# A change to a kernel

A Trainium2 kernel in Tile. Each change is traced through the code before it is run; then its result is given, and at the end why.

## The inputs

From the reference program:

~~~python
D_MODEL = 1024
BATCH = 1
SEQ = 512
DEPTH = 1
GRID_W = 64
CTX_LEN = 256
HEAD_DIM = 64
ATTN_HEADS = 8
ATTN_KV_HEADS = 2
GQA_GROUP = ATTN_HEADS // ATTN_KV_HEADS
RET_HEADS = 8
ATTN_WIDTH = ATTN_HEADS * HEAD_DIM
KV_WIDTH = ATTN_KV_HEADS * HEAD_DIM
RET_WIDTH = RET_HEADS * HEAD_DIM
MIX_WIDTH = ATTN_WIDTH + RET_WIDTH
IN_PROJ_WIDTH = ATTN_WIDTH + 2 * KV_WIDTH + 4 * RET_WIDTH
SPLITS = (ATTN_WIDTH, ATTN_WIDTH + KV_WIDTH, ATTN_WIDTH + 2 * KV_WIDTH,
          ATTN_WIDTH + 2 * KV_WIDTH + RET_WIDTH, ATTN_WIDTH + 2 * KV_WIDTH + 2 * RET_WIDTH,
          ATTN_WIDTH + 2 * KV_WIDTH + 3 * RET_WIDTH)
FFN_HIDDEN = -(-8 * D_MODEL // (3 * 256)) * 256
N_MOD = 6
QBLOCK = 128
RET_CHUNK = 128
ROPE_BASE = 10000.0
ATTN_SCALE = HEAD_DIM ** -0.5
EPS = 1e-6
N_MIXERS = 2
N_HY_LAYERS = (DEPTH + N_MIXERS - 1) // N_MIXERS
N_ML_LAYERS = DEPTH // N_MIXERS
SHORT_W = 3
HY_EMB_BANDS = 16
HY_EMB_DIM = 1 + 2 * HY_EMB_BANDS
HY_FILTER_WIDTH = 64
ML_HEADS = 4
def setup_inputs(seed=0):
    out = dict(first_inputs(seed))
    for name, value in second_inputs(seed + 1).items():
        if name != "x":
            out[name + "_2"] = value
    return out
def setup_inputs(seed=0):
    import zlib
    import numpy as np
    out = dict(_drawn_inputs(seed))
    spreads = {}
    factors = {'g_post_mix': 3.685,
     'g_pre_ffn': 2.929,
     'g_post_ffn': 3.753,
     'q_norm_g': 8.0,
     'k_norm_g': 8.0,
     'mod_b_2': 3.708,
     'norm_g_2': 8.0,
     'final_g_2': 19.845,
     'hy_b_in_2': 8.0,
     'hy_sc_b_2': 8.0,
     'hy_f_b1_2': 8.0,
     'hy_f_b2_2': 8.0,
     'hy_f_b3_2': 7.363,
     'hy_freq_2': 8.0,
     'hy_b_out_2': 200.0,
     'ffn_conv_b_2': 58.98}
    for name, (base, spread) in spreads.items():
        noise = np.random.default_rng([zlib.crc32(name.encode()), seed]).standard_normal(out[name].shape)
        drawn = base * np.exp(spread * noise) if base else spread * noise
        out[name] = jnp.asarray(drawn.astype(out[name].dtype))
    for name, factor in factors.items():
        out[name] = (out[name] * factor).astype(out[name].dtype)
    return out
~~~

## The kernel

This version passes the check below. Parts that the changes do not touch are left out, as marked.

~~~python
import math
from contextlib import ExitStack
import numpy as np
import concourse.bass as bass
from concourse import mybir
from concourse.masks import make_identity
F32 = mybir.dt.float32
F32R = mybir.dt.float32r
AF = mybir.ActivationFunctionType
ALU = mybir.AluOpType
AX = mybir.AxisListType
PSUM = bass.MemoryType.PSUM
DRAM = bass.MemoryType.DRAM
D = 1024
N = 512
NCTX = 256
KD = 8
FH = 2816
EPS = 1e-6
C1 = 6.28125
C2 = 2.0 * math.pi - C1
MAGIC = 12582912.0
PI_LO = 3.1415925
# ... lines 24 to 27 left out
def build(ctx, tc, d):
    nc = tc.nc
    V, A, G, PE = nc.vector, nc.scalar, nc.gpsimd, nc.tensor
    uid = [0]
    def nm(s):
        uid[0] += 1
        return f"{s}_{uid[0]}"
    const = ctx.enter_context(tc.tile_pool(name="const", bufs=1))
    tmp = ctx.enter_context(tc.tile_pool(name="tmp", bufs=2))
    dram = ctx.enter_context(tc.tile_pool(name="dram", bufs=1, space=DRAM))
    psp = ctx.enter_context(tc.tile_pool(name="psp", bufs=2, space=PSUM))
    def t4(shape, dt=F32):
        return tmp.tile(shape, dt, tag="t4", name=nm("t4"), bufs=NT4)
    def t2(shape, dt=F32):
        return tmp.tile(shape, dt, tag="t2", name=nm("t2"), bufs=NT2)
    def sm(shape, dt=F32):
        return tmp.tile(shape, dt, tag="sm", name=nm("sm"), bufs=12)
    def pa2():
        return psp.tile([128, 2, 512], F32, tag="pa", name=nm("pa"), bufs=2)
    def pb():
        return psp.tile([128, 512], F32, tag="pb", name=nm("pb"), bufs=3)
    def pg():
        return psp.tile([128, 512], F32, tag="pg", name=nm("pg"), bufs=1)
    def f(ap):
        return ap.bitcast(F32)
    def split(hi, lo, src):
        A.activation(hi, src, AF.Copy)
        V.tensor_tensor(lo, src, f(hi), op=ALU.subtract)
    def wload(view, shape, own=True):
        raw = tmp.tile(shape, F32, tag="raw", name=nm("raw"), bufs=4)
        nc.sync.dma_start(out=raw, in_=view)
        if own:
            hi = tmp.tile(shape, F32R, tag="hi", name=nm("hi"), bufs=4)
            lo = tmp.tile(shape, F32R, tag="lo", name=nm("lo"), bufs=4)
        else:
            hi, lo = t4(shape, F32R), t4(shape, F32R)
        split(hi, lo, raw)
        return hi, lo
    def mm3(ps, pairs, start=True, stop=True):
        ops = ([(a, c) for a, b, c, e in pairs] + [(a, e) for a, b, c, e in pairs]
               + [(b, c) for a, b, c, e in pairs])
        for i, (l, r) in enumerate(ops):
            PE.matmul(ps, l, r, start=start and i == 0, stop=stop and i == len(ops) - 1)
    def bcl(a, n):
        return a.rearrange("p (m o) -> p m o", o=1).to_broadcast([a.shape[0], a.shape[1], n])
    def hchunks(n):
        his, los = [], []
        for _ in range(n):
            a = t4([128, 2, 512], F32R)
            his.append(a[:, 0])
            los.append(a[:, 1])
        return his, los
    ident = const.tile([128, 128], F32, name="ident")
    make_identity(nc, ident)
    mhalf = const.tile([128, 8], F32, name="mhalf")
    G.memset(mhalf, -0.5)
    def rstd(out, ms):
        G.tensor_scalar(out, ms, 1.0, EPS, op0=ALU.mult, op1=ALU.add)
        G.tensor_tensor(out, out, mhalf[:, :out.shape[-1]], op=ALU.pow)
    tabs = {}
    def load_tabs(i0, i1):
        raws = {}
        for i in range(i0, i1):
            raws[i] = t2([128, 4, 128])
            nc.sync.dma_start(out=raws[i], in_=d["k_tab"][:, 4 * i:4 * i + 4])
        return raws
    def split_tabs(raws):
        for i, raw in raws.items():
            hl = t4([128, 2, 4, 128], F32R)
            split(hl[:, 0], hl[:, 1], raw)
            tabs[i] = hl
    def tb(i):
        return tabs[i // 4][:, 0, i % 4], tabs[i // 4][:, 1, i % 4]
    def load_tok(src, eng=None):
        t = t4([128, 1024])
        (eng or nc.sync).dma_start(out=t, in_=src)
        return t
    vrows = t2([128, 4, 128])
    nc.sync.dma_start(out=vrows, in_=d["p_rows"].rearrange("(b p) e -> p b e", p=128))
    cols = const.tile([128, 512], F32, name="cols")
# ... lines 108 to 111 left out
    def col(key, i=0, w=1):
        return cols[:, _ROWS[key] + i:_ROWS[key] + i + w]
# ... lines 114 to 116 left out
    sel12 = const.tile([12, 12, 32], F32, name="sel12")
    V.tensor_copy(sel12, ident[:12, :12].rearrange("p (a o) -> p a o", o=1).to_broadcast([12, 12, 32]))
    selr = const.tile([128, 4, 128], F32, name="selr")
    V.tensor_copy(selr, ident[:, 0:128:32].rearrange("p (a o) -> p a o", o=1).to_broadcast([128, 4, 128]))
    cm = const.tile([128, 2, 8, 32], F32, name="cm")
    V.memset(cm, 0.0)
    csl = const.tile([128, 24], F32, name="csl")
# ... lines 124 to 127 left out
    modc = const.tile([128, 2, 48], F32, name="modc")
    modcc = const.tile([128, 16], F32, name="modcc")
    mrow = {}
    def mod_round(blk, r):
        w = d["w_mod"] if blk == 0 else d["mod_w_2"]
        br = t2([12, 512])
        nc.sync.dma_start(out=br, in_=d["b_mod"] if blk == 0 else d["mod_b_2"])
        ps = pg()
        for k in range(8):
            raws = []
            for h in range(2):
                if blk + r == 0 and k >= 6:
                    raw = t4([128, 1024])
                else:
                    tag = ("raw", "hi", "lo")[k % 3] if blk + r == 0 else "raw"
                    raw = tmp.tile([128, 1024], F32, tag=tag, name=nm("raw"), bufs=4)
                nc.sync.dma_start(out=raw, in_=w[128 * k:128 * k + 128, 2048 * r + 1024 * h:2048 * r + 1024 * h + 1024])
                raws.append(raw)
            for g in range(4):
                PE.matmul(ps[32 * g:32 * g + 32], cm[:, blk, k], raws[g // 2][:, 512 * (g % 2):512 * (g % 2) + 512],
                          start=k == 0, stop=False, tile_position=(0, 32 * g))
            yield
        for g in range(4):
            PE.matmul(ps[32 * g:32 * g + 32], sel12[:, 4 * r + g], br, start=False, stop=True,
                      tile_position=(0, 32 * g))
        ms = tmp.tile([128, 512], F32, tag="ms", name=nm("ms"), bufs=4)
        V.tensor_copy(ms, ps)
        pt = pg()
        for q in range(4):
            PE.transpose(pt[:, 128 * q:128 * q + 128], ms[:, 128 * q:128 * q + 128], ident)
        src = pt.rearrange("p (q g e) -> p g q e", q=4, g=4)
        V.tensor_copy(modc[:, blk, 16 * r:16 * r + 16].rearrange("p (g q) -> p g q", g=4), src[:, :, :, 0])
        if blk == 0 and r == 0:
            V.tensor_copy(modcc.rearrange("p (g q) -> p g q", g=4), src[:, :, :, 1])
        mrow[blk, r] = ms
        yield
    def make_gate(blk, r, g0, gpost):
        dst = t4([128, 1024])
        for h in range(2):
            pg = pb()
            PE.matmul(pg, selr[:, g0 + h], mrow[blk, r], start=True, stop=True)
            o = slice(512 * h, 512 * h + 512)
            if gpost is None:
                A.activation(dst[:, o], pg, AF.Copy)
            else:
                V.tensor_tensor(dst[:, o], pg, gpost[:, o], op=ALU.mult)
        return dst
    scol = const.tile([128, 5, 8], F32, name="scol")
    def make_scale(i, sc, gk, g0=0):
        V.scalar_tensor_tensor(scol[:, i], sc, 1.0, col(gk, g0, 8), op0=ALU.add, op1=ALU.mult)
    wor = []
    def load_wor(ch2):
        t = t4([128, 2, 512])
        for h in range(2):
            src = d["hy_f_wout_2"].rearrange("k (w n) -> k w n", w=2)[:, :, 512 * ch2:512 * ch2 + 512]
            nc.sync.dma_start(out=t[64 * h:64 * h + 64], in_=src)
        wor.append(t)
    first = mod_round(0, 0)
    next(first)
    load_wor(0)
    negt = const.tile([128, 4], F32, name="negt")
    nc.sync.dma_start(out=negt, in_=d["k_negt"])
    delta = t4([128, 1024])
    nc.sync.dma_start(out=delta, in_=d["k_delta"].partition_broadcast(128))
    next(first)
    raws = load_tabs(0, 3)
    for _ in range(6):
        next(first)
    tok_in = {}
    for name, n in (("ctx", 2), ("x", 4)):
        for t in range(n):
            tok_in[name, t] = load_tok(d[name][128 * t:128 * t + 128])
    load_wor(1)
    fbt = fpar[:, 192:196]
    hcur = None
    for l in range(3):
        ps = pb()[:, 0:256]
        for h in range(2):
            p = slice(64 * h, 64 * h + 64)
            if l == 0:
                q = slice(64 * h, 64 * h + 33)
                PE.matmul(ps[p], fpar[q, 0:64], fpar[q, 196 + 256 * h:452 + 256 * h], start=True, stop=True,
                          tile_position=(64 * h, 64 * h))
            else:
                PE.matmul(ps[p], fpar[p, 64 * l:64 * l + 64], hcur[p], start=True, stop=True,
                          tile_position=(64 * h, 64 * h))
        u = t2([128, 256])
        V.tensor_scalar(u, ps, fbt[:, l:l + 1], fbt[:, 3:4], op0=ALU.add, op1=ALU.mult)
        kq = t2([128, 256])
        V.tensor_scalar(kq, u, 1.0 / (2.0 * math.pi), MAGIC, op0=ALU.mult, op1=ALU.add)
        V.tensor_scalar(kq, kq, MAGIC, None, op0=ALU.subtract)
        for cst in (C1, C2):
            V.scalar_tensor_tensor(u, kq, -cst, u, op0=ALU.mult, op1=ALU.add)
        V.tensor_scalar(u, u, PI_LO, -PI_LO, op0=ALU.min, op1=ALU.max)
        hcur = t2([128, 256])
        A.activation(hcur, u, AF.Sin)
    hst = t2([128, 512], F32R)
    hrd = t2([128, 256], F32R)
    A.activation(hrd, hcur, AF.Copy)
    for h in range(2):
        p = slice(64 * h, 64 * h + 64)
        o = slice(256 * h, 256 * h + 256)
        A.activation(hst[0:64, o], hrd[p].bitcast(F32), AF.Copy)
        V.tensor_tensor(hst[64:128, o], hcur[p], f(hrd[p]), op=ALU.subtract)
    kspec = dram.tile([128, 4, 4, 2, 256], F32, name="kspec")
    ones = const.tile([128, 32], F32, name="ones")
    V.memset(ones, 1.0)
    FC = [0, 1, 2, 3]
    FCN = {2: 4, 3: 5}
    FS = [6, 7, 8, 9]
    FSN = {2: 10, 3: 11}
    def fwd_terms(part, name):
        base, neg = (FC, FCN) if part == 0 else (FS, FSN)
        r0 = 0 if name[0] == "P" else 1
        r1 = r0 + 2
        return [(base[r0], r0), (neg[r1] if name[1:] else base[r1], r1)]
    sinv = const.tile([128, 8], F32, name="sinv")
    f_ab, f_in = {}, {}
    def filter_in(q):
        wo = t4([128, 2, 2, 256], F32R)
        split(wo[:, 0], wo[:, 1], wor[q // 2][:, :, 256 * (q % 2):256 * (q % 2) + 256])
        win_ = t4([128, 4, 256])
        for r in range(4):
            A.activation(win_[:, r], delta[:, 256 * q:256 * q + 256], AF.Exp, scale=negt[:, r:r + 1])
        f_in[q] = wo, win_
    def filter_taps(q):
        wo, win_ = f_in.pop(q)
        hvs, sas, ab, avs = [], [], [], []
        for r in range(4):
            ps = pb()
            for l in range(2):
                PE.matmul(ps, hst[:, 128 * r:128 * r + 128], wo[:, l].rearrange("p w e -> p (w e)"),
                          start=l == 0, stop=l == 1)
            hv = t2([128, 2, 256])
            V.tensor_tensor(hv, ps.rearrange("p (w e) -> p w e", w=2),
                            win_[:, r:r + 1].to_broadcast([128, 2, 256]), op=ALU.mult)
            if r == 0:
                V.memset(hv[0:1, 1], 0.0)
            hvs.append(hv)
        for r in range(4):
            sa = t2([128, 2, 256])
            for i, op in enumerate((ALU.add, ALU.subtract)):
                G.tensor_tensor(sa[:, i], hvs[r][:, 0], hvs[r][:, 1], op=op)
            sas.append(sa)
        for r in range(4):
            hl = t4([128, 2, 2, 256], F32R)
            split(hl[:, 0], hl[:, 1], sas[r])
            ab.append(hl)
        for r in range(4):
            av_ = t2([128, 512])
            A.activation(av_, hvs[r].rearrange("p w e -> p (w e)"), AF.Abs)
            avs.append(av_)
        ps = pb()
        for c in range(2):
            for n in range(8):
                PE.matmul(ps[:, 32 * c:32 * c + 32], avs[n // 2][:, 256 * (n % 2) + 128 * c:256 * (n % 2) + 128 * c + 128],
                          ones, start=n == 0, stop=n == 7)
        V.reciprocal(sinv[:, 2 * q:2 * q + 2], ps[:, 0:64:32])
        f_ab[q] = ab
    def filter_dft(q):
        ab = f_ab.pop(q)
        kb = [t4([128, 2, 2, 256]) for _ in range(2)]
        def tr(ps, part, tpart, name):
            mm3(ps, [(tb(ti)[0], tb(ti)[1], ab[r][:, 0, part], ab[r][:, 1, part]) for ti, r in fwd_terms(tpart, name)])
        for i, (pn_, qn_) in enumerate((("P", "Q"), ("P'", "Q'"))):
            ps = pa2()
            for part in range(2):
                o = slice(256 * part, 256 * part + 256)
                tr(ps[:, 0, o], part, part, pn_)
                tr(ps[:, 1, o], part, part if i == 0 else 1 - part, qn_)
            qs_ = t2([128, 512])
            if i == 0:
                A.activation(qs_, ps[:, 1], AF.Copy)
            else:
                A.activation(qs_[:, 0:256], ps[:, 1, 0:256], AF.Copy)
                A.activation(qs_[:, 256:512], ps[:, 1, 256:512], AF.Copy, scale=-1.0)
            for n, op in enumerate((ALU.add, ALU.subtract)):
                V.tensor_tensor(kb[n][:, i].rearrange("p a e -> p (a e)"), ps[:, 0], qs_, op=op)
        for n in range(2):
            nc.sync.dma_start(out=kspec[:, q, 2 * n:2 * n + 2], in_=kb[n])
    for _ in first:
        pass
    make_scale(0, modc[:, 0, 8:16], "g_pre_mix")
    make_scale(1, modcc[:, 8:16], "g_pre_mix")
    def fillers1():
        yield from mod_round(0, 1)
        yield from mod_round(0, 2)
        make_scale(2, modc[:, 0, 32:40], "g_pre_ffn")
    def fillers2():
        for r in range(3):
            yield from mod_round(1, r)
        make_scale(3, modc[:, 1, 8:16], "norm_g", 0)
        make_scale(4, modc[:, 1, 32:40], "norm_g", 8)
    filler = [fillers1(), fillers2()]
    def fill(i, n=1):
        for _ in range(n):
            next(filler[i], None)
    class NormT:
        def __init__(self, scale, bias, hi, lo):
            self.scale, self.bias, self.hi, self.lo, self.xh = scale, bias, hi, lo, {}
        def tile(self, t, src, keep=True):
            ss = sm([128, 2])
            xn = t4([128, 1024]) if keep else src
            junk = tmp.tile([128, 1024], F32, tag="junk", name=nm("junk"), bufs=1)
            A.activation(junk, src, AF.Square, scale=1.0 / 32, accum_out=ss[:, 0:1])
            rstd(ss[:, 1:2], ss[:, 0:1])
            V.tensor_scalar(xn, src, ss[:, 1:2], None, op0=ALU.mult)
            self.xh[t] = xn
        def pair(self, t):
            scale, bias = self.scale, self.bias
            o = slice(128 * (t - 1), 128 * (t - 1) + 256)
            for c0 in range(0, 8, 2):
                ps = pb()
                for c in range(c0, c0 + 2):
                    for u in range(2):
                        p0 = 256 * (c - c0) + 128 * u
                        PE.transpose(ps[:, p0:p0 + 128], self.xh[t - 1 + u][:, 128 * c:128 * c + 128], ident)
                hf = t2([128, 512])
                for c in range(c0, c0 + 2):
                    pc = ps[:, 256 * (c - c0):256 * (c - c0) + 256]
                    hc = hf[:, 256 * (c - c0):256 * (c - c0) + 256]
                    A.activation(self.hi[c][:, o], pc, AF.Identity, bias=bias[:, c:c + 1], scale=scale[:, c:c + 1])
                    V.tensor_scalar(hc, pc, scale[:, c:c + 1], bias[:, c:c + 1], op0=ALU.mult, op1=ALU.add)
                    eng = G if c0 % 4 == 2 else V
                    eng.tensor_tensor(self.lo[c][:, o], hc, f(self.hi[c][:, o]), op=ALU.subtract)
    c_hi, c_lo = [], []
    for _ in range(4):
        t = t4([128, 2, 2, 256], F32R)
        c_hi += [t[:, 0, i] for i in range(2)]
        c_lo += [t[:, 1, i] for i in range(2)]
    split_tabs(raws)
    filter_in(0)
    for q in range(5):
        if q < 3:
            filter_in(q + 1)
        if q < 4:
            filter_taps(q)
        if q > 0:
            filter_dft(q - 1)
    ntc = NormT(scol[:, 1], modcc[:, 0:8], c_hi, c_lo)
    for t in range(2):
        ntc.tile(t, tok_in["ctx", t], keep=False)
    h_hi, h_lo = hchunks(8)
    nt = NormT(scol[:, 0], modc[:, 0, 0:8], h_hi, h_lo)
    for t in range(4):
        nt.tile(t, tok_in["x", t], keep=False)
    ntc.pair(1)
    nt.pair(1)
    nt.pair(3)
    rope = t2([128, 2, 4, 64])
    nc.sync.dma_start(out=rope, in_=d["k_rope"])
    pbc = const.tile([128, 144], F32, name="pbc")
    nc.sync.dma_start(out=pbc, in_=d["p_bcast"].partition_broadcast(128))
    qkg = pbc[:, 0:128].rearrange("p (a e) -> p a e", a=2)
    ropeg = t4([128, 2, 2, 4, 64])
    for s in range(2):
        for e in range(2):
            G.tensor_tensor(ropeg[:, s, e], rope[:, e],
                            qkg[:, s].rearrange("p (o e) -> p o e", o=1).to_broadcast([128, 4, 64]), op=ALU.mult)
    rpos = const.tile([128, 4], F32, name="rpos")
    nc.sync.dma_start(out=rpos, in_=d["k_rpos"])
    lg = const.tile([128, 2, 8], F32, name="lg")
    A.activation(lg, pbc[:, 128:144].rearrange("p (a e) -> p a e", a=2), AF.Exp)
    V.tensor_scalar(lg, lg, -1.0, None, op0=ALU.mult)
    qdec = const.tile([128, 8, 2], F32, name="qdec")
    kdec = const.tile([128, 8, 2], F32, name="kdec")
    for i in range(2):
        A.activation(qdec[:, :, i], lg[:, i], AF.Exp, scale=rpos[:, i:i + 1])
        A.activation(kdec[:, :, i], lg[:, i], AF.Exp, scale=rpos[:, 2 + i:3 + i])
    V.tensor_scalar(kdec, kdec, 0.125, None, op0=ALU.mult)
    cdec = const.tile([128, 8], F32, name="cdec")
    for i in range(2):
        s = slice(64 * i, 64 * i + 64)
        A.activation(cdec[s], lg[s, i], AF.Exp, scale=128.0)
    dm = t2([128, 4, 128])
    nc.sync.dma_start(out=dm, in_=d["k_dist"])
    mask = t4([128, 8, 128])
    for h in range(8):
        mt = t2([128, 2, 128])
        for i in range(2):
            A.activation(mt[:, i], dm[:, i], AF.Exp, scale=lg[:, i, h:h + 1])
        G.tensor_tensor(mt, mt, dm[:, 2:4], op=ALU.mult)
        G.tensor_tensor(mask[:, h], mt[:, 0], mt[:, 1], op=ALU.add)
    win = d["w_in"].rearrange("(k p) n -> p k n", p=128)
    def proj(c0, w, toks):
        out = {}
        big = [pa2(), pa2()]
        for t in toks:
            out[t] = pb() if t in ("c0", "c1") else big[t // 2][:, t % 2]
        ks = 1024 // w
        for k0 in range(0, 8, ks):
            wh, wl = wload(win[:, k0:k0 + ks, c0:c0 + w], [128, ks, w])
            for t in toks:
                xh, xl, u = (c_hi, c_lo, int(t[1])) if t in ("c0", "c1") else (h_hi, h_lo, t)
                s = slice(128 * u, 128 * u + 128)
                mm3(out[t][:, :w], [(xh[k0 + k][:, s], xl[k0 + k][:, s], wh[:, k], wl[:, k]) for k in range(ks)],
                    start=k0 == 0, stop=k0 + ks == 8)
        return out
    def rope_apply(out, src, cosb, sinb, nh):
        s3 = src.rearrange("p (h e) -> p h e", h=nh)
        bc = lambda a: a.rearrange("p (o e) -> p o e", o=1).to_broadcast([128, nh, 64])
        a = t2([128, nh, 64])
        b = t2([128, nh, 64])
        V.tensor_tensor(a, s3, bc(cosb), op=ALU.mult)
        V.tensor_tensor(b, s3, bc(sinb), op=ALU.mult)
        G.tensor_tensor(out[:, :, 0:32], a[:, :, 0:32], b[:, :, 32:64], op=ALU.subtract)
        G.tensor_tensor(out[:, :, 32:64], b[:, :, 0:32], a[:, :, 32:64], op=ALU.add)
    def T4(dst, src_of, eng=None):
        pt = pb()
        for c in range(4):
            PE.transpose(pt[:, 128 * c:128 * c + 128], src_of(c), ident)
        A.activation(dst, pt.rearrange("p (c e) -> p c e", c=4), AF.Copy)
    ALLT = ["c0", "c1", 0, 1, 2, 3]
    vr = [t4([128, 2, 512]) for _ in range(2)]
    vrc = t4([128, 2, 512])
    vch = lambda k: vrc[:, int(k[1])] if k in ("c0", "c1") else vr[k // 2][:, k % 2]
    pv = proj(1792, 512, ALLT)
    for t in ALLT:
        A.activation(vch(t), pv[t], AF.Copy)
    kT = [t4([128, 4, 256]) for _ in range(2)]
    st = [t4([128, 2, 512]) for _ in range(2)]
    stn = lambda n: st[n // 2][:, n % 2]
    pk = proj(1280, 512, ["c0", "c1", 0, 3, 1, 2])
    kfb = {}
    cur = [None]
    def state_step(s, cf, cb):
        ps = pb()
        for h in range(8):
            for i, c in ((0, cf), (1, cb)):
                PE.matmul(ps[64 * i:64 * i + 64, 64 * h:64 * h + 64], kfb[c][:, h, i], vch(c)[:, 64 * h:64 * h + 64],
                          start=True, stop=True, tile_position=(0, 64 * i))
        if s == 0:
            cur[0] = t2([128, 512])
            V.tensor_copy(cur[0], ps)
            return
        dec = t2([128, 512])
        V.tensor_tensor(dec.rearrange("p (h e) -> p h e", h=8), cur[0].rearrange("p (h e) -> p h e", h=8),
                        bcl(cdec, 64), op=ALU.mult)
        if s < 4:
            cur[0] = t2([128, 512])
            V.tensor_tensor(cur[0], dec, ps, op=ALU.add)
            A.activation(stn(s - 1)[0:64], cur[0][0:64], AF.Copy)
            A.activation(stn(4 - s)[64:128], cur[0][64:128], AF.Copy)
        else:
            V.tensor_tensor(stn(3)[0:64], dec[0:64], ps[0:64], op=ALU.add)
            V.tensor_tensor(stn(0)[64:128], dec[64:128], ps[64:128], op=ALU.add)
    for ta, tb_, steps in (("c0", "c1", (0, 1)), (0, 3, (2,)), (1, 2, (3, 4))):
        for t in (ta, tb_):
            ps = pk[t]
            kfb[t] = t4([128, 8, 2, 64])
            if t in ("c0", "c1"):
                for i in range(2):
                    V.tensor_tensor(kfb[t][:, :, i], ps.rearrange("p (h e) -> p h e", h=8), bcl(kdec[:, :, i], 64), op=ALU.mult)
            else:
                kn = t2([128, 8, 64])
                rope_apply(kn, ps, rope[:, 0, t], rope[:, 1, t], 8)
                for i in range(2):
                    G.tensor_tensor(kfb[t][:, :, i], kn, bcl(kdec[:, :, i], 64), op=ALU.mult)
                T4(kT[t // 2][:, :, 128 * (t % 2):128 * (t % 2) + 128],
                   lambda c: kn[:, 2 * c:2 * c + 2].rearrange("p h e -> p (h e)"))
        for i, s in enumerate(steps):
            state_step(s, ta if i == 0 else tb_, tb_ if i == 0 else ta)
    pq = proj(768, 512, [0, 1, 2, 3])
    qn, qT, qfT = {}, {}, {}
    for t in range(4):
        qn_ = t2([128, 8, 64])
        rope_apply(qn_, pq[t], rope[:, 0, t], rope[:, 1, t], 8)
        qT[t] = t2([128, 4, 128])
        T4(qT[t], lambda c: qn_[:, 2 * c:2 * c + 2].rearrange("p h e -> p (h e)"))
# ... lines 497 to 510 left out
    def r_score(t):
        am = t4([128, 8, 128])
        for hh in range(2):
            pt = pb()
            for c in range(4):
                p0 = 64 * hh
                PE.matmul(pt[:, 128 * c:128 * c + 128], kT[t // 2][p0:p0 + 64, c, 128 * (t % 2):128 * (t % 2) + 128],
                          qT[t][p0:p0 + 64, c], start=True, stop=True)
            V.tensor_tensor(am[:, hh:8:2], pt.rearrange("p (c e) -> p c e", c=4), mask[:, hh:8:2], op=ALU.mult)
        ams[t] = am
    def r_out(t):
        po = pb()
        for h in range(8):
            s = slice(64 * h, 64 * h + 64)
            PE.matmul(po[:, s], ams[t][:, h], vr[t // 2][:, t % 2, s], start=True, stop=False)
            PE.matmul(po[:, s], qfT[t][:, h], stn(t)[:, s], start=False, stop=True)
        o3 = po.rearrange("p (h e) -> p h e", h=8)
        mu = sm([128, 3, 8])
        V.tensor_reduce(mu[:, 0], o3, axis=AX.X, op=ALU.add)
        V.tensor_scalar(mu[:, 0], mu[:, 0], 1.0 / 64, None, op0=ALU.mult)
        oc = t2([128, 8, 64])
        V.tensor_tensor(oc, o3, bcl(mu[:, 0], 64), op=ALU.subtract)
        sq = t2([128, 8, 64])
        A.activation(sq, oc, AF.Square, scale=0.125)
        V.tensor_reduce(mu[:, 1], sq, axis=AX.X, op=ALU.add)
        rstd(mu[:, 2], mu[:, 1])
        sg = sgate[t // 2][:, t % 2]
        G.tensor_tensor(oc, oc, bcl(mu[:, 2], 64), op=ALU.mult)
        V.tensor_tensor(sg, sg, oc.rearrange("p h e -> p (h e)"), op=ALU.mult)
    def r_trans(t):
        sg = sgate[t // 2][:, t % 2]
        pt = pb()
        for c in range(4):
            PE.transpose(pt[:, 128 * c:128 * c + 128], sg[:, 128 * c:128 * c + 128], ident)
        hl = rhl[t]
        p3 = pt.rearrange("p (c e) -> p c e", c=4)
        A.activation(hl[:, 0], p3, AF.Copy)
        V.tensor_tensor(hl[:, 1], p3, f(hl[:, 0]), op=ALU.subtract)
    akT = [[t4([128, 2, 384], F32R) for _ in range(2)] for _ in range(2)]
    av = [t4([128, 3, 2, 128], F32R) for _ in range(2)]
    pkv = proj(512, 256, ALLT)
    def akv(t):
        ps = pkv[ALLT[t]]
        ss = sm([128, 2, 2])
        sq = t2([128, 128])
        A.activation(sq, ps[:, 0:128], AF.Square, scale=0.125)
        V.tensor_reduce(ss[:, 0], sq.rearrange("p (h e) -> p h e", h=2), axis=AX.X, op=ALU.add)
        rstd(ss[:, 1], ss[:, 0])
        kn = t2([128, 2, 64])
        if t < 2:
            V.tensor_tensor(kn, ps[:, 0:128].rearrange("p (h e) -> p h e", h=2),
                            qkg[:, 1].rearrange("p (o e) -> p o e", o=1).to_broadcast([128, 2, 64]), op=ALU.mult)
        else:
            rope_apply(kn, ps[:, 0:128], ropeg[:, 1, 0, t - 2], ropeg[:, 1, 1, t - 2], 2)
        kf = t2([128, 2, 64])
        V.tensor_tensor(kf, kn, bcl(ss[:, 1], 64), op=ALU.mult)
        kk = t2([128, 2, 2, 2, 64], F32R)
        A.activation(kk[:, :, 0], kf.rearrange("p h (o e) -> p h o e", o=1).to_broadcast([128, 2, 2, 64]), AF.Copy)
        for i in range(2):
            V.tensor_tensor(kk[:, :, 1, i], kf, f(kk[:, :, 0, 0]), op=ALU.subtract)
        pt = pb()
        for g in range(2):
            for l in range(2):
                o = 256 * g + 128 * l
                PE.transpose(pt[:, o:o + 128], f(kk[:, g, l]).rearrange("p i e -> p (i e)"), ident)
        for g in range(2):
            A.activation(akT[g][t // 3][:, :, 128 * (t % 3):128 * (t % 3) + 128],
                         pt[:, 256 * g:256 * g + 256].rearrange("p (l e) -> p l e", l=2), AF.Copy)
        vps = ps[:, 128:256].rearrange("p (h e) -> p h e", h=2)
        va = av[t // 3][:, t % 3]
        A.activation(va[:, :, 0:64], vps, AF.Copy)
        V.tensor_tensor(va[:, :, 64:128], vps, f(va[:, :, 0:64]), op=ALU.subtract)
    r_score(0)
    r_out(0)
    r_score(1)
    for t in range(6):
        akv(t)
        if t == 1:
            r_out(1)
            r_score(2)
        if t == 3:
            r_trans(0)
            r_out(2)
            r_score(3)
        fill(0)
    aqT = [t4([128, 2, 512], F32R) for _ in range(4)]
    paq = proj(0, 512, [0, 1, 2, 3])
    def aq(t):
        ps = paq[t]
        ss = sm([128, 2, 8])
        sq = t2([128, 512])
        A.activation(sq, ps, AF.Square, scale=0.125)
        V.tensor_reduce(ss[:, 0], sq.rearrange("p (h e) -> p h e", h=8), axis=AX.X, op=ALU.add)
        rstd(ss[:, 1], ss[:, 0])
        qn_ = t2([128, 8, 64])
        rope_apply(qn_, ps, ropeg[:, 0, 0, t], ropeg[:, 0, 1, t], 8)
        qf = t2([128, 8, 64])
        V.tensor_tensor(qf, qn_, bcl(ss[:, 1], 64), op=ALU.mult)
        qs = t4([128, 8, 128], F32R)
        A.activation(qs[:, :, 0:64], qf, AF.Copy)
        V.tensor_tensor(qs[:, :, 64:128], qf, f(qs[:, :, 0:64]), op=ALU.subtract)
        for hh in range(2):
            pt = pb()
            for c in range(4):
                PE.transpose(pt[:, 128 * c:128 * c + 128], f(qs[:, 4 * hh + c]), ident)
            for c2 in range(2):
                A.activation(aqT[2 * hh + c2][:, :, 128 * t:128 * t + 128],
                             pt[:, 256 * c2:256 * c2 + 256].rearrange("p (c e) -> p c e", c=2), AF.Copy)
    aq(0)
    r_trans(1)
    r_out(3)
    aq(1)
    r_trans(2)
    aq(2)
    r_trans(3)
    aq(3)
    def rowvec(key):
        t = t4([128, 1024])
        nc.sync.dma_start(out=t, in_=d[key].partition_broadcast(128))
        return t
    m_hi, m_lo = hchunks(4)
    att = {}
    steps = [(h, qh, u) for h in range(8) for qh in range(2) for u in range(2)]
    pns, pTs = {}, {}
    def a_score(h, qh, u):
        g, t = h // 4, 2 * qh + u
        s2 = pa2()
        for kh in range(2):
            for l in range(2):
                PE.matmul(s2[:, kh, 0:384], aqT[h // 2][:, h % 2, 128 * t:128 * t + 128], akT[g][kh][:, l],
                          start=l == 0, stop=l == 1)
        mx = sm([128, 4])
        V.tensor_reduce(mx[:, 0:1], s2[:, :, 0:384], axis=AX.XY, op=ALU.max)
        V.tensor_scalar(mx[:, 1:2], mx[:, 0:1], -0.125, None, op0=ALU.mult)
        pn = t4([128, 2, 384])
        A.activation(pn, s2[:, :, 0:384], AF.Exp, bias=mx[:, 1:2], scale=0.125, accum_out=mx[:, 2:3])
        V.reciprocal(mx[:, 3:4], mx[:, 2:3])
        G.tensor_scalar(pn, pn, mx[:, 3:4], 1.0, op0=ALU.mult, op1=ALU.mult)
        pns[h, qh, u] = pn
    def a_trans(h, qh, u):
        if u == 0:
            pTs[h, qh] = [[t4([128, 3, 256], F32R) for _ in range(2)] for _ in range(2)]
        pT = pTs[h, qh]
        pn = pns.pop((h, qh, u))
        for kh in range(2):
            pt = pb()
            for c in range(3):
                PE.transpose(pt[:, 128 * c:128 * c + 128], pn[:, kh, 128 * c:128 * c + 128], ident)
            p3 = pt[:, :384].rearrange("p (c e) -> p c e", c=3)
            o = slice(128 * u, 128 * u + 128)
            A.activation(pT[kh][0][:, :, o], p3, AF.Copy)
            V.tensor_tensor(pT[kh][1][:, :, o], p3, f(pT[kh][0][:, :, o]), op=ALU.subtract)
    def a_out(h, qh):
        pT = pTs.pop((h, qh))
        if h % 2 == 0 and qh == 0:
            att[h // 2] = t2([128, 512])
        po = pb()[:, 0:256]
        n = 0
        for i in range(2):
            for kc in range(6):
                PE.matmul(po, av[kc // 3][:, kc % 3, h // 4], pT[kc // 3][i][:, kc % 3], start=n == 0, stop=n == 11)
                n += 1
        lo = t2([64, 256])
        A.activation(lo, po[64:128], AF.Copy)
        V.tensor_tensor(att[h // 2][64 * (h % 2):64 * (h % 2) + 64, 256 * qh:256 * qh + 256], po[0:64], lo, op=ALU.add)
        if h % 2 == 1 and qh == 1:
            split(m_hi[h // 2], m_lo[h // 2], att.pop(h // 2))
    LAG = 2
    for i in range(len(steps) + LAG + 1):
        if i < len(steps):
            a_score(*steps[i])
        if 0 <= i - LAG < len(steps):
            a_trans(*steps[i - LAG])
        if i - LAG - 1 >= 0 and steps[i - LAG - 1][2] == 1:
            a_out(*steps[i - LAG - 1][:2])
        if i % 2 == 1:
            fill(0)
    fill(0, 99)
    def at(a, t):
        return a(t) if callable(a) else a[:, 128 * t:128 * t + 128]
    def out_mm(ps, w, hi, lo, k0, t, nk):
        mm3(ps, [(at(hi[k0 + k], t), at(lo[k0 + k], t), w[0][:, k], w[1][:, k]) for k in range(2)],
            start=k0 == 0, stop=k0 + 2 == nk)
    def out_load(view, k, hf):
        return wload(view[:, k:k + 2, 512 * hf:512 * hf + 512], [128, 2, 512])
    def out_part(view, hi, lo, nk, n0, finish):
        for hf in range(2):
            big = pa2()
            po = [big[:, 0], big[:, 1]]
            if hf == 0:
                big = pa2()
                po += [big[:, 0], big[:, 1]]
            else:
                po += [pb(), pb()]
            for k0 in range(0, nk, 2):
                w = out_load(view, n0 + k0, hf)
                for t in range(4):
                    out_mm(po[t], w, hi, lo, k0, t, nk)
                if k0 % 4 == 2:
                    fill(1)
            for t in range(4):
                finish(t, hf, po[t])
    def out_last(view, hi, lo, nk, n0, finish):
        po = [[pb(), pb()], [pb(), pg()]]
        for p in range(2):
            if p == 1:
                for t in range(2):
                    big = pa2()
                    po.append([big[:, 0], big[:, 1]])
            for k0 in range(0, nk, 2):
                ws = [out_load(view, n0 + k0, hf) for hf in range(2)]
                for t in (2 * p, 2 * p + 1):
                    for hf in range(2):
                        out_mm(po[t][hf], ws[hf], hi, lo, k0, t, nk)
                if p == 1 and k0 in (0, 2):
                    finish(k0 // 2, po[k0 // 2])
        for t in (2, 3):
            finish(t, po[t])
    gate = make_gate(0, 1, 0, rowvec("g_post_mix"))
    xt = [load_tok(d["x"][128 * t:128 * t + 128]) for t in range(4)]
    f_hi, f_lo = hchunks(8)
    nt0 = NormT(scol[:, 2], modc[:, 0, 24:32], f_hi, f_lo)
    xsave = dram.tile([512, 1024], F32, name="xsave")
    def finish(t, po):
        ss = sm([128, 4])
        for h in range(2):
            junk = t2([128, 512])
            A.activation(junk, po[h], AF.Square, scale=1.0 / 32, accum_out=ss[:, h:h + 1])
        V.tensor_scalar(ss[:, 2:3], ss[:, 0:1], ss[:, 1:2], EPS, op0=ALU.add, op1=ALU.add)
        G.tensor_tensor(ss[:, 3:4], ss[:, 2:3], mhalf[:, 0:1], op=ALU.pow)
        for h in range(2):
            o = slice(512 * h, 512 * h + 512)
            g_ = t2([128, 512])
            V.scalar_tensor_tensor(g_, po[h], ss[:, 3:4], gate[:, o], op0=ALU.mult, op1=ALU.mult)
            V.tensor_tensor(xt[t][:, o], xt[t][:, o], g_, op=ALU.add)
        nc.sync.dma_start(out=xsave[128 * t:128 * t + 128], in_=xt[t])
        nt0.tile(t, xt[t])
        if t == 1:
            nt0.pair(1)
    out_last(d["w_out"].rearrange("(k p) n -> p k n", p=128), m_hi + r_hi, m_lo + r_lo, 8, 0, finish)
    def up_pair(view, c0, hi, lo, ps):
        for k0 in range(0, 8, 4):
            wh, wl = wload(view[:, k0:k0 + 4, c0:c0 + 256], [128, 4, 256])
            for i in range(2):
                s = slice(128 * i, 128 * i + 128)
                mm3(ps[i], [(wh[:, k, s], wl[:, k, s], hi[k0 + k], lo[k0 + k]) for k in range(4)],
                    start=k0 == 0, stop=k0 == 4)
            if k0 == 0:
                fill(1)
        return ps
    def up_first(view, cs, hi, lo, pss, mid):
        ws = [[wload(view[:, k0:k0 + 4, c0:c0 + 256], [128, 4, 256]) for k0 in (0, 4)] for c0 in cs]
        for th in range(2):
            o = slice(256 * th, 256 * th + 256)
            for w, ps in zip(ws, pss):
                for i in range(2):
                    s = slice(128 * i, 128 * i + 128)
                    mm3(ps[i][:, o], [(w[k // 4][0][:, k % 4, s], w[k // 4][1][:, k % 4, s], hi[k][:, o], lo[k][:, o])
                                      for k in range(8)])
            if th == 0:
                mid()
    def pairs_ps():
        big = pa2()
        return [big[:, 0], big[:, 1]], [pb(), pb()]
    def ffn(hi, lo, w_up, w_dn, act, part_done, start, finish, parts, mid):
        upv = w_up.rearrange("(k p) n -> p k n", p=128)
        dnv = w_dn.rearrange("(k p) n -> p k n", p=128)
        for part, (p0, p1) in enumerate(parts):
            nch = 2 * (p1 - p0)
            hh, hl = [], []
            for jp in range(p0, p1):
                a_, b_ = hchunks(2)
                hh += a_
                hl += b_
                cs = (FH + 256 * jp, 256 * jp)
                pss = pairs_ps()
                if jp == 0:
                    up_first(upv, cs, hi, lo, pss, mid)
                else:
                    for c0, ps in zip(cs, pss):
                        up_pair(upv, c0, hi, lo, ps)
                if jp == 0:
                    fill(1, 2)
                for i in range(2):
                    j = 2 * jp + i
                    act(j, pss[1][i], pss[0][i], hh[j - 2 * p0], hl[j - 2 * p0])
            if part == len(parts) - 1:
                fill(1, 99)
                start()
                out_last(dnv, hh, hl, nch, 2 * p0, finish)
            else:
                out_part(dnv, hh, hl, nch, 2 * p0, part_done)
    def act1(j, ap, bp, oh, ol):
        s = t2([128, 512])
        A.activation(s, ap, AF.Silu)
        V.tensor_tensor(s, s, bp, op=ALU.mult)
        split(oh, ol, s)
    y, un = {}, {}
    u_hi, u_lo = [], []
    nt1 = NormT(scol[:, 3], modc[:, 1, 0:8], u_hi, u_lo)
    def part1(t, hf, ps):
        if hf == 0:
            y[t] = t4([128, 1024])
        A.activation(y[t][:, 512 * hf:512 * hf + 512], ps, AF.Copy)
    def start1():
        un["gate"] = make_gate(0, 2, 2, rowvec("g_post_ffn"))
        un["x"] = [load_tok(xsave[128 * t:128 * t + 128]) for t in range(4)]
    def finish1(t, po):
        ss = sm([128, 2])
        for h in range(2):
            o = slice(512 * h, 512 * h + 512)
            V.tensor_tensor(y[t][:, o], po[h], y[t][:, o], op=ALU.add)
        junk = tmp.tile([128, 1024], F32, tag="junk", name=nm("junk"), bufs=1)
        A.activation(junk, y[t], AF.Square, scale=1.0 / 32, accum_out=ss[:, 0:1])
        rstd(ss[:, 1:2], ss[:, 0:1])
        V.scalar_tensor_tensor(y[t], y[t], ss[:, 1:2], un["gate"], op0=ALU.mult, op1=ALU.mult)
        V.tensor_tensor(y[t], un["x"][t], y[t], op=ALU.add)
        nc.sync.dma_start(out=xsave[128 * t:128 * t + 128], in_=y[t])
        nt1.tile(t, y[t])
        if t == 1:
            h, l = hchunks(8)
            u_hi.extend(h)
            u_lo.extend(l)
            nt1.pair(1)
    ffn(f_hi, f_lo, d["w_ffn_in"], d["w_ffn_out"], act1, part1, start1, finish1, PARTS1, lambda: nt0.pair(3))
    split_tabs(load_tabs(0, 6))
    hin = d["hy_w_in_2"].rearrange("(k p) n -> p k n", p=128)
    cbias = const.tile([128, 24], F32, name="cbias")
    V.tensor_tensor(cbias, col("sc_w", 24, 24), col("hy_b_in", 0, 24), op=ALU.mult)
    V.tensor_tensor(cbias, cbias, col("sc_b", 0, 24), op=ALU.add)
    def hy_conv(ps, cidx, out):
        pr = t2([128, 512])
        A.activation(pr, ps, AF.Identity, bias=col("hy_b_in", cidx))
        A.activation(out, ps, AF.Identity, bias=cbias[:, cidx:cidx + 1], scale=col("sc_w", 24 + cidx))
        V.scalar_tensor_tensor(out[:, 1:512], pr[:, 0:511], col("sc_w", cidx), out[:, 1:512], op0=ALU.mult, op1=ALU.add)
        V.scalar_tensor_tensor(out[:, 0:511], pr[:, 1:512], col("sc_w", 48 + cidx), out[:, 0:511], op0=ALU.mult, op1=ALU.add)
    z = {}
    def hy_z(cp):
        cs = (1024 + 256 * cp, 2048 + 256 * cp)
        pss = pairs_ps()
        if cp == 0:
            up_first(hin, cs, u_hi, u_lo, pss, lambda: nt1.pair(3))
        else:
            for c0, ps in zip(cs, pss):
                up_pair(hin, c0, u_hi, u_lo, ps)
        z[cp] = t4([128, 2, 512])
        for i in range(2):
            c = 2 * cp + i
            a_ = t2([128, 512])
            hy_conv(pss[0][i], 8 + c, a_)
            b_ = t2([128, 512])
            hy_conv(pss[1][i], 16 + c, b_)
            V.tensor_tensor(z[cp][:, i], a_, b_, op=ALU.mult)
    o_hi, o_lo = [], []
    def hy_x0(cp):
        big = pa2()
        p0 = up_pair(hin, 256 * cp, u_hi, u_lo, [big[:, 0], big[:, 1]])
        h, l = hchunks(2)
        for i in range(2):
            c = 2 * cp + i
            a_ = t2([128, 512])
            hy_conv(p0[i], c, a_)
            V.tensor_tensor(a_, a_, z[cp][:, i], op=ALU.mult)
            split(h[i], l[i], a_)
        o_hi.extend(h)
        o_lo.extend(l)
    IC0, IC1, IC2, IC2N, IC3, IS0N, IS1N, IS2, IS2N, IS3, IS3N, IC1N = range(12, 24)
    def hy_long(cb):
# ... lines 879 to 891 left out
        def trz(ps, name):
            for pt_ in range(2):
                mm3(ps[:, 256 * pt_:256 * pt_ + 256],
                    [(tb(ti)[0], tb(ti)[1], zT[0][:, r], zT[1][:, r]) for ti, r in fwd_terms(pt_, name)])
        Z = [t4([128, 2, 512]) for _ in range(2)]
# ... lines 897 to 913 left out
        Y = [t4([128, 2, 2, 256]) for _ in range(2)]
# ... lines 915 to 924 left out
        E = []
# ... lines 926 to 972 left out
    def finish_h(t, po):
        for h in range(2):
            o = slice(512 * h, 512 * h + 512)
            g_ = t2([128, 512])
            V.tensor_tensor(g_, po[h], gate1[:, o], op=ALU.mult)
            V.tensor_tensor(xt[t][:, o], xt[t][:, o], g_, op=ALU.add)
        nt2.tile(t, xt[t])
        if t == 1:
            nt2.pair(1)
    out_last(d["hy_w_out_2"].rearrange("(k p) n -> p k n", p=128), o_hi, o_lo, 8, 0, finish_h)
    def cw(tap, j):
        i = 22 * tap + j
        return col("conv_w", i) if i < 99 else col("conv_w2", i - 99)
    def act2(j, ap, gp, oh, ol):
        acc = t2([128, 512])
# ... lines 988 to 1004 left out
    def part2(t, hf, ps):
        o = slice(512 * hf, 512 * hf + 512)
        g_ = t2([128, 512])
        V.tensor_tensor(g_, ps, gate2[:, o], op=ALU.mult)
        G.tensor_tensor(xt[t][:, o], xt[t][:, o], g_, op=ALU.add)
    def finish2(t, po):
        for h in range(2):
            o = slice(512 * h, 512 * h + 512)
            g_ = t2([128, 512])
            V.tensor_tensor(g_, po[h], gate2[:, o], op=ALU.mult)
            V.tensor_tensor(xt[t][:, o], xt[t][:, o], g_, op=ALU.add)
        ss = sm([128, 2])
        junk = t4([128, 1024])
        A.activation(junk, xt[t], AF.Square, scale=1.0 / 32, accum_out=ss[:, 0:1])
        rstd(ss[:, 1:2], ss[:, 0:1])
        V.scalar_tensor_tensor(junk, xt[t], ss[:, 1:2], fg, op0=ALU.mult, op1=ALU.mult)
        nc.sync.dma_start(out=d["out"][128 * t:128 * t + 128], in_=junk)
    ffn(f_hi, f_lo, d["ffn_w_up_2"], d["ffn_w_down_2"], act2, part2, lambda: None, finish2, PARTS2, lambda: nt2.pair(3))
def _constants():
# ... lines 1024 to 1040 left out
    C, S = [], []
# ... lines 1042 to 1057 left out
_ROWS = {
# ... lines 1059 to 1061 left out
_SHAPES = {
# ... lines 1063 to 1094 left out
def kernel(**inputs):
    import concourse.bacc as _bacc
    import concourse.tile as _tile
    from concourse.bass_utils import run_bass_kernel_spmd as _run
    nc = _bacc.Bacc("TRN2", target_bir_lowering=False, num_devices=1)
    arrays, d = {f"in_{name}": a for name, a in _arrays(inputs).items()}, {}
    for name, a in arrays.items():
        d[name[3:]] = nc.dram_tensor(name, a.shape, mybir.dt.from_np(a.dtype), kind="ExternalInput").ap()
    d["out"] = nc.dram_tensor("out_0", (N, D), F32, kind="ExternalOutput").ap()
# ... lines 1104 to 1108 left out
~~~

## The check

Each version is built for the chip and then run in the instruction-level simulator with its race detector on. The run must end, and the outputs must be finite and agree with the reference within bounds. A version can fail by a data race, a semaphore race, a deadlock, NaN or inf, wrong values, a read of memory that it has not written, or a refusal by the build. The simulator fills memory that was never written with NaN and refuses most reads of bytes that still belong to an earlier tile. Tile gives a tile its slot at its first write; tiles of one tag take their slots in the order in which the code first writes them, while other ready work may be reordered; a deadlock over slots is found when the kernel is built.

## Change 1, to the kernel above

~~~diff
--- before.py
+++ after.py
@@ -683,9 +683,9 @@
             a_trans(*steps[i - LAG])
         if i - LAG - 1 >= 0 and steps[i - LAG - 1][2] == 1:
             a_out(*steps[i - LAG - 1][:2])
-        if i % 2 == 1:
-            fill(0)
-    fill(0, 99)
+        fill(0)
+        fill(1)
+    fill(0,99)
     def at(a, t):
         return a(t) if callable(a) else a[:, 128 * t:128 * t + 128]
     def out_mm(ps, w, hi, lo, k0, t, nk):
~~~

### Trace

1. The diff has one hunk, in the attention loop `for i in range(len(steps) + LAG + 1)`.
 - `if i % 2 == 1: fill(0)` becomes `fill(0)` on every trip.
 - A new `fill(1)` follows it on every trip, so `fillers2` (`mod_round(1, r)`) now starts inside attention.
 - `fill(0,99)` differs only in spacing.
 - Touched: PSUM tag "pg" (bufs=1), SBUF tags "raw" (bufs=4), "ms" (bufs=4) and "t2", plus `modc`, `cm`, `sel12`, `scol`.

2. Trips: `steps` has 8·2·2 = 32 entries and LAG is 2, so i runs 0 to 34. A `mod_round` yields after each of k = 0..7 and once after its tail, which is 9 calls. `fillers1` runs two rounds, `mod_round(0, 1)` (A) and `mod_round(0, 2)` (C). The `akv` loop calls `fill(0)` six times, so A has done k = 0..5 on the printed lines. Lines 497 to 510 are left out, so any call there is unknown.

3. Values: does `fillers2` read anything not yet produced? `cm[:, blk, k]` and `sel12` are written in the opening part (the writes into `cm` after its memset are left out). `w_mod` and `mod_w_2` are inputs, and `modc[:, 1, ...]` is a separate region of `modc`. `make_scale(3, modc[:, 1, 8:16], ...)` comes after all three rounds of the same generator. Nothing is read early, so this closes.

4. Operands: `fill(1)` issues the same matmuls, transposes and VectorE copies as `fill(0)`, with PSUM outputs from TensorE and PSUM reads on VectorE. The four matmuls of a k go to partitions 32g of one bank, in different quadrants, and the Trainium skill makes the zero region the bank times the quadrants written. No operand is illegal.

5. The "pg" tag: `ps = pg()` is kept live across eight yields and bufs is 1. Can two generators hold it at once? First writes in code order:
 - `ps_A`: already written at A's k = 0.
 - i=0: A does k=6; B (`mod_round(1, 0)`) does k=0, first write of `ps_B`.
 - i=1: A k=7; B k=1.
 - i=2: A's tail: the `sel12` matmuls, `V.tensor_copy(ms, ps)`, then `pt = pg()` with transposes, first write of `pt_A`; B k=2.
 - i=3: C begins, k=0, first write of `ps_C`; B k=3.
 The order is `ps_A`, `ps_B`, `pt_A`, `ps_C`. `ps_B` needs `ps_A` released, and `pt_A` needs `ps_B` released, so B must reach its own `ms` copy. `ps_C` then needs `pt_A` released.

6. Does the first link already block? `ps_A` needs raws A6 and A7 and its tail. "raw" has 4 slots, and every k takes two, since `tag = ... else "raw"` applies when blk + r is not 0. A6 and B0 fill the four. A6's matmuls finish and A7 takes its two. A7's matmuls finish, and A's tail needs no raw. With reordering allowed, A's work can pass the waiting B0 matmuls, `ps_A` is copied out and released, and `ps_B` starts. This link is satisfiable.

7. Second link, from i=2 on. "raw" first writes in code order: B2, C0, B3, C1, B4, C2, and so on.
 - B2 and C0 hold four slots.
 - B2's matmuls run into `ps_B`; its two slots go to B3.
 - C0's matmuls need `ps_C`, so they wait on `pt_A` and therefore on all of B. C0 keeps its two slots.
 - B3's matmuls run; its two slots go to C1, which precedes B4 in code.
 - C0 and C1 now hold all four slots. B4's DMA has none.
 `ps_C` waits for `pt_A`, `pt_A` for `ps_B`, `ps_B` for the B4 to B7 matmuls, B4 for a raw slot, and the slots for C0's matmuls into `ps_C`. The cycle is complete.

8. Could a reorder avoid it? Within one tag the first writes keep code order, so B4 cannot pass C1 and `pt_A` cannot pass `ps_B`. Other ready work (attention scores) uses "pa", "pb", "t4", "t2" and "sm" and frees neither "pg" nor "raw". A `wload`, which also takes "raw", appears in none of the attention functions.

9. Does an unseen shift of the `fillers1` position matter? If A stood earlier, for instance at k=0, A's later raws would lie behind B's raws while `ps_B` waited for `ps_A`, and the same kind of cycle would arise sooner. Only `fillers1` being nearly exhausted before the loop would avoid it, which needs about twelve unseen calls.

10. Weighing: values, operands and initialisation hold up. The fault is the interleaving of two `mod_round` generators over a single "pg" slot and four "raw" slots. The cycle follows from slot order on every schedule, before any simulation. The forecast is a slot deadlock found while building.

Verdict before the run: it deadlocks (chance of passing: 4 in 100).

### Result

The version deadlocked.

~~~text
DeadlockException: Deadlock detected!
Tile pg_563_2927 (needed by I-2928, InstMatmult from kernel.py::157) is waiting for a slot of tag 'pg' of pool 'psp' (bufs=1); all of that tag's slots are held by pg_543_2856.
Tile raw_591_3037 (needed by I-3038, InstDMACopy from kernel.py::144) is waiting for a slot of tag 'raw' of pool 'tmp' (bufs=4); all of that tag's slots are held by raw_573_2968, raw_574_2970, raw_589_3029, raw_590_3031.
If the tiles on a line above must be live at the same time, raise bufs= for their tag or give some of them another tag.
  line 1104, in kernel: with _tile.TileContext(nc, schedule_with_timeline_sim=True) as tc, ExitStack() as ctx:
~~~

## Trying a fix

Steps 5 and 7 found it: pg_543 is `ps_B`, pg_563 (line 157, a transpose) is `pt_A`, raw_573, raw_574, raw_589 and raw_590 are C0 and C1, raw_591 is B4. The repair must finish `fillers1` before `fillers2` starts, and leave no round open at loop end.

~~~diff
--- before.py
+++ after.py
@@ -685,5 +685,6 @@
             a_out(*steps[i - LAG - 1][:2])
         fill(0)
-        fill(1)
+        if i >= 17:
+            fill(1)
     fill(0,99)
     def at(a, t):
~~~

`fillers1` has 18 yields, six spent in the `akv` loop, so it ends by i=12. Trips 17 to 34 give `fillers2` 18 calls, two whole rounds, so no "pg" tile is open when `out_last` takes `pg()`. The fifth "ms" tile can reuse the slot of round (0, 0); the sixth comes after `make_gate(0, 1, ...)`. The held `br` in "t2" is the remaining risk, with NT2 not printed, yet only one round is open at once. A pass is likely. Chance of passing: 91 in 100.

The patched version passed the check.

The run confirms that the patched order builds and passes; it was not run on a chip. The patch cures the fault, but gives up overlapping the two fillers and starts `fillers2` only at i=17. The cause's "must finish `fillers1` before `fillers2` starts" asks too much: it suffices that only one round is open at a time. The value of stopping at a round's end was not tested alone. No other printed place needs mending.

## Why change 1 failed

The rule that decides is given with the check: tiles of one tag are first written in code order. So two `mod_round` rounds, each keeping `ps = pg()` across its yields, cannot be interleaved freely over one "pg" slot and four "raw" slots.

Before the change, the six `fill(0)` calls of the `akv` loop and the 17 at odd i in the attention loop (23 in all, 19 needed) exhausted `fillers1` before any `fill(1)`.

On a chip. The build stops while the instructions are being ordered, so no program exists and nothing reaches a chip.

The trace in hindsight. The forecast before the first run was right, and step 7 decided it.

Step 9 is false in "needs about twelve unseen calls". By the same slot rule (not run), the cycle is already avoided if `mod_round(0, 2)` does k=6 at i=0. That takes 9 + 6 = 15 earlier calls, nine more than the six of the `akv` loop.

Steps 2 and 9 left open whether left-out lines call `fill`. The tile names in the message fit the position that the printed calls give, with `mod_round(0, 1)` at k=6 at i=0. The patched version counts its 18 calls of `fillers2` from the trips alone, and further unseen `fill(0)` calls would only end `fillers1` sooner.

To carry over. When a change advances two generators alternately, and each keeps a tile of a single-slot tag across its yields, list the first writes of every shared tag in code order and check that the holder can still get its remaining load slots before the other generator's waiting loads take them.
